# Two-phase SBUF pools, one shared PSUM tag, and a partial Strassen–Winograd product for the output and second MLP projections

A Trainium2 kernel in Tile, reviewed for correctness before it was run.

## The reference

~~~python
import jax, jax.numpy as jnp
from jax import lax
import numpy as np
D_MODEL = 2048
BATCH = 1
SEQ = 256
DEPTH = 2
GRID_W = 64
MLA_HEADS = 8
Q_LORA = 512
KV_LORA = 512
QK_NOPE = 128
QK_ROPE = 64
V_HEAD = 128
ROPE_THETA = 10000.0
Q_BLOCK = 128
NA_HEADS = 8
NA_HEAD_DIM = 128
NA_KH = 8
NA_KW = 16
D_FF = 4 * D_MODEL
EPS = 1e-6
MLA_W = MLA_HEADS * V_HEAD
NA_W = NA_HEADS * NA_HEAD_DIM
IN_WIDTHS = (Q_LORA, KV_LORA, QK_ROPE, NA_W, NA_W, NA_W, D_MODEL, D_MODEL)
IN_SPLITS = tuple(int(v) for v in np.cumsum(IN_WIDTHS)[:-1])
IN_TOTAL = int(sum(IN_WIDTHS))
kernel_name = "hybrid_mla_natten_sqrelu_encoder"
def rmsnorm(x, g):
    xf = x.astype(jnp.float32)
    y = xf * lax.rsqrt(jnp.mean(xf * xf, axis=-1, keepdims=True) + EPS)
    return (y * g.astype(jnp.float32)).astype(x.dtype)
def rope(x, cos, sin):
    x1, x2 = jnp.split(x, 2, axis=-1)
    return jnp.concatenate([x1 * cos - x2 * sin, x2 * cos + x1 * sin], axis=-1)
def mla_attention(q_nope, q_pe, k_nope, k_pe, v):
    B, S, H, _ = q_nope.shape
    nblk = S // Q_BLOCK
    scale = (QK_NOPE + QK_ROPE) ** -0.5
    qn_b = q_nope.reshape(B, nblk, Q_BLOCK, H, QK_NOPE).transpose(1, 0, 2, 3, 4)
    qp_b = q_pe.reshape(B, nblk, Q_BLOCK, H, QK_ROPE).transpose(1, 0, 2, 3, 4)
    def block(args):
        qn, qp = args
        s = (jnp.einsum('bqhd,bkhd->bhqk', qn, k_nope)
             + jnp.einsum('bqhd,bkd->bhqk', qp, k_pe)).astype(jnp.float32) * scale
        p = jax.nn.softmax(s, axis=-1).astype(v.dtype)
        return jnp.einsum('bhqk,bkhd->bqhd', p, v)
    out = lax.map(block, (qn_b, qp_b))
    return out.transpose(1, 0, 2, 3, 4).reshape(B, S, H * V_HEAD)
def neighbourhood_attention(q, k, v, rpb):
    B, S, H, d = q.shape
    rows = S // GRID_W
    kh = min(NA_KH, rows)
    r = jnp.arange(rows)
    row_start = jnp.clip(r - kh // 2, 0, rows - kh)
    row_idx = row_start[:, None] + jnp.arange(kh)[None, :]
    c = jnp.arange(GRID_W)
    col_start = jnp.clip(c - NA_KW // 2, 0, GRID_W - NA_KW)
    col_ok = (c[None, :] >= col_start[:, None]) & (c[None, :] < col_start[:, None] + NA_KW)
    qg = q.reshape(B, rows, GRID_W, H, d)
    kg = k.reshape(B, rows, GRID_W, H, d)[:, row_idx]
    vg = v.reshape(B, rows, GRID_W, H, d)[:, row_idx]
    s = jnp.einsum('brqhd,brikhd->brhqik', qg, kg).astype(jnp.float32) * (d ** -0.5)
    dy = row_idx - r[:, None] + (NA_KH - 1)
    dx = jnp.clip(c[None, :] - c[:, None], -(NA_KW - 1), NA_KW - 1) + (NA_KW - 1)
    bias = rpb.astype(jnp.float32)[:, dy][..., dx]
    bias = bias.transpose(1, 0, 3, 2, 4)
    s = jnp.where(col_ok[:, None, :], s + bias[None], -jnp.inf)
    p = jax.nn.softmax(s.reshape(B, rows, H, GRID_W, kh * GRID_W), axis=-1)
    p = p.reshape(B, rows, H, GRID_W, kh, GRID_W).astype(v.dtype)
    out = jnp.einsum('brhqik,brikhd->brqhd', p, vg)
    return out.reshape(B, S, H * d)
def setup_inputs(seed: int = 0) -> dict:
    key = jax.random.key(seed)
    ks = jax.random.split(key, 16)
    f32 = jnp.float32
    def w(k, shape, fan_in):
        return jax.random.normal(k, shape, f32) * fan_in ** -0.5
    def gain(k, shape):
        return 1.0 + 0.01 * jax.random.normal(k, shape, f32)
    return {
        "x": jax.random.normal(ks[0], (BATCH, SEQ, D_MODEL), f32),
        "norm_mix": gain(ks[1], (DEPTH, D_MODEL)),
        "w_in": w(ks[2], (DEPTH, D_MODEL, IN_TOTAL), D_MODEL),
        "norm_qa": gain(ks[3], (DEPTH, Q_LORA)),
        "w_uq": w(ks[4], (DEPTH, Q_LORA, MLA_HEADS * (QK_NOPE + QK_ROPE)), Q_LORA),
        "norm_kva": gain(ks[5], (DEPTH, KV_LORA)),
        "w_ukv": w(ks[6], (DEPTH, KV_LORA, MLA_HEADS * (QK_NOPE + V_HEAD)), KV_LORA),
        "rpb": 0.02 * jax.random.normal(ks[7], (DEPTH, NA_HEADS, 2 * NA_KH - 1, 2 * NA_KW - 1), f32),
        "w_o_mla": w(ks[8], (DEPTH, MLA_W, D_MODEL), MLA_W),
        "w_o_na": w(ks[9], (DEPTH, NA_W, D_MODEL), NA_W),
        "w_out": w(ks[10], (DEPTH, D_MODEL, D_MODEL), D_MODEL),
        "norm_mlp": gain(ks[11], (DEPTH, D_MODEL)),
        "w_ff1": w(ks[12], (DEPTH, D_MODEL, D_FF), D_MODEL),
        "w_ff2": w(ks[13], (DEPTH, D_FF, D_MODEL), D_FF),
        "norm_final": gain(ks[14], (D_MODEL,)),
    }
def reference(x, norm_mix, w_in, norm_qa, w_uq, norm_kva, w_ukv, rpb, w_o_mla, w_o_na,
              w_out, norm_mlp, w_ff1, w_ff2, norm_final):
    B, S, _ = x.shape
    pos = jnp.arange(S, dtype=jnp.float32)
    inv_freq = 1.0 / (ROPE_THETA ** (jnp.arange(0, QK_ROPE, 2, dtype=jnp.float32) / QK_ROPE))
    ang = pos[:, None] * inv_freq[None, :]
    cos = jnp.cos(ang).astype(x.dtype)
    sin = jnp.sin(ang).astype(x.dtype)
    for l in range(DEPTH):
        u = rmsnorm(x, norm_mix[l])
        proj = u @ w_in[l]
        c_q, c_kv, k_pe, q_na, k_na, v_na, gate_a, gate_b = jnp.split(proj, IN_SPLITS, axis=-1)
        q = (rmsnorm(c_q, norm_qa[l]) @ w_uq[l]).reshape(B, S, MLA_HEADS, QK_NOPE + QK_ROPE)
        kv = (rmsnorm(c_kv, norm_kva[l]) @ w_ukv[l]).reshape(B, S, MLA_HEADS, QK_NOPE + V_HEAD)
        q_nope, q_pe = q[..., :QK_NOPE], q[..., QK_NOPE:]
        k_nope, v = kv[..., :QK_NOPE], kv[..., QK_NOPE:]
        q_pe = rope(q_pe, cos[:, None, :], sin[:, None, :])
        k_pe = rope(k_pe, cos, sin)
        y_a = mla_attention(q_nope, q_pe, k_nope, k_pe, v) @ w_o_mla[l]
        hs = (B, S, NA_HEADS, NA_HEAD_DIM)
        y_b = neighbourhood_attention(q_na.reshape(hs), k_na.reshape(hs), v_na.reshape(hs), rpb[l]) @ w_o_na[l]
        merged = jax.nn.sigmoid(gate_a) * y_a + jax.nn.sigmoid(gate_b) * y_b
        x = x + merged @ w_out[l]
        h = rmsnorm(x, norm_mlp[l]) @ w_ff1[l]
        x = x + jnp.square(jax.nn.relu(h)) @ w_ff2[l]
    return rmsnorm(x, norm_final)
_drawn_inputs = setup_inputs
def setup_inputs(seed=0):
    import zlib
    import numpy as np
    out = dict(_drawn_inputs(seed))
    spreads = {}
    factors = {'norm_mix': 8.0,
     'norm_qa': 8.0,
     'norm_kva': 8.0,
     'rpb': 8.0,
     'norm_mlp': 4.886,
     'norm_final': 5.589}
    for name, (base, spread) in spreads.items():
        noise = np.random.default_rng([zlib.crc32(name.encode()), seed]).standard_normal(out[name].shape)
        drawn = base * np.exp(spread * noise) if base else spread * noise
        out[name] = __import__('jax').numpy.asarray(drawn.astype(out[name].dtype))
    for name, factor in factors.items():
        out[name] = (out[name] * factor).astype(out[name].dtype)
    return out
~~~

## The kernel before

This version passed the check below.

~~~python
from contextlib import ExitStack
import concourse.bass as bass
import concourse.tile as tile
from concourse import mybir
from concourse.masks import make_identity
from concourse._compat import with_exitstack
F32 = mybir.dt.float32
F32R = mybir.dt.float32r
AF = mybir.ActivationFunctionType
ALU = mybir.AluOpType
AX = mybir.AxisListType
P = 128
S = 256
D = 2048
DEPTH = 2
LORA = 512
HEADS = 8
NOPE, ROPE, VD = 128, 64, 128
GRID_W = 64
NA_KH, NA_KW = 8, 16
EPS = 1e-6
NEG = -1.0e30
RPB_W = 2 * NA_KW - 1
NC = D // P
C_Q, C_KV, C_KPE, C_QN, C_KN, C_VN, C_GA, C_GB = 0, 512, 1024, 1088, 2112, 3136, 4160, 6208
MLA_SCALE = float((NOPE + ROPE) ** -0.5)
NA_SCALE = float(128 ** -0.5)
G_MIX, G_MLP, G_QA, G_KVA, G_ALL = 0, 2 * NC, 4 * NC, 4 * NC + 8, 4 * NC + 16
NSLOT, ABANKS, SMALL, RBUFS, HBUFS = 44, 3, 8, 3, 4
SPACING, LAG1, LAG2 = 6, 13, 3
@with_exitstack
def trunk(ctx: ExitStack, tc: tile.TileContext, x, w_in, w_uq, w_ukv, rpb, w_o_mla, w_o_na,
          w_out, w_ff1, w_ff2, gains, gain_fin, cos, sin, turns, halves, mask, out):
    nc = tc.nc
    const = ctx.enter_context(tc.tile_pool(name="const", bufs=1))
    wpool = ctx.enter_context(tc.tile_pool(name="wpool", bufs=4))
    slots = ctx.enter_context(tc.tile_pool(name="slots", bufs=NSLOT))
    tmp = ctx.enter_context(tc.tile_pool(name="tmp", bufs=2))
    psum = ctx.enter_context(tc.tile_pool(name="psum", bufs=8, space=bass.MemoryType.PSUM))
    def bank():
        return psum.tile([P, 512], F32, tag="bank", name="bank", bufs=8 - ABANKS)
    def abank():
        return psum.tile([P, 512], F32, tag="abank", name="abank", bufs=ABANKS)
    def pair():
        return slots.tile([P, 512], F32R, tag="slot", name="pair")
    def wide():
        return slots.tile([P, 512], F32, tag="slot", name="wide")
    def small():
        return tmp.tile([P, S], F32, tag="small", name="small", bufs=SMALL)
    ident = const.tile([P, P], F32, name="ident")
    make_identity(nc, ident)
    ones = const.tile([P, P], F32, name="ones")
    nc.gpsimd.memset(ones, 1.0)
    mhalf = const.tile([P, 2], F32, name="mhalf")
    nc.gpsimd.memset(mhalf, -0.5)
    g_sb = const.tile([P, G_ALL], F32, name="g_sb")
    nc.scalar.dma_start(g_sb, gains)
    cos_sb = const.tile([P, S], F32, name="cos_sb")
    nc.gpsimd.dma_start(cos_sb, cos)
    sin_sb = const.tile([P, S], F32, name="sin_sb")
    nc.gpsimd.dma_start(sin_sb, sin)
    turn = const.tile([P, P], F32, name="turn")
    nc.gpsimd.dma_start(turn, turns)
    half = const.tile([P, 2], F32, name="half")
    nc.gpsimd.dma_start(half, halves)
    mask_sb = const.tile([P, GRID_W], F32, name="mask_sb")
    nc.gpsimd.dma_start(mask_sb, mask)
    xt = [const.tile([P, D], F32, name=f"xt{t}") for t in range(2)]
    pending, queued, clock = [], [], [0, -100]
    def tick():
        clock[0] += 1
        for i, (ready, gen) in enumerate(pending):
            if ready <= clock[0]:
                advance(i)
                return
        if queued and clock[0] - clock[1] >= SPACING:
            clock[1] = clock[0]
            pending.append((clock[0], queued.pop(0)))
            advance(len(pending) - 1)
    def advance(i):
        gen = pending[i][1]
        lag = next(gen, None)
        if lag is None:
            pending.pop(i)
        else:
            pending[i] = (clock[0] + lag, gen)
    def drain():
        while pending or queued:
            if pending:
                clock[0] = max(clock[0], pending[0][0])
            tick()
    def start(gen, lag):
        pending.append((clock[0] + lag, gen))
    def have(acts, k):
        while acts[k] is None:
            advance(min(range(len(pending)), key=lambda i: pending[i][0]))
        return acts[k]
    def split(dst, src, scale=1.0):
        nc.scalar.activation(dst[:, :S], src, AF.Copy, scale=scale)
        if isinstance(scale, float) and scale == 1.0:
            nc.vector.tensor_tensor(dst[:, S:], src, dst[:, :S].bitcast(F32), op=ALU.subtract)
        else:
            nc.vector.scalar_tensor_tensor(dst[:, S:], src, scale, dst[:, :S].bitcast(F32),
                                           op0=ALU.mult, op1=ALU.subtract)
    def weights(w, nk, c0, n, before=None):
        step = 2 if before else 4
        for k0 in range(0, nk, 2):
            if before:
                before(k0)
            if k0 % step == 0:
                raw = wpool.tile([P, 2048], F32, tag="raw", name="raw", bufs=RBUFS)
                raw = raw[:, :step * n].rearrange("p (k n) -> p k n", n=n)
                nc.sync.dma_start(raw, w[k0 * P:(k0 + step) * P, c0:c0 + n].rearrange("(k p) n -> p k n", p=P))
            hi = wpool.tile([P, 1024], F32R, tag="hi", name="hi", bufs=HBUFS)
            lo = wpool.tile([P, 1024], F32R, tag="lo", name="lo", bufs=HBUFS)
            hi, lo = (t[:, :2 * n].rearrange("p (k n) -> p k n", n=n) for t in (hi, lo))
            src = raw[:, k0 % step:k0 % step + 2]
            nc.scalar.copy(hi, src)
            nc.vector.tensor_tensor(lo, src, hi.bitcast(F32), op=ALU.subtract)
            yield k0, hi, lo
    def weights_twice(w, nk, c0, n):
        raw = wpool.tile([P, 2048], F32, tag="raw", name="raw", bufs=RBUFS)
        raw = raw[:, :nk * n].rearrange("p (k n) -> p k n", n=n)
        nc.sync.dma_start(raw, w[:nk * P, c0:c0 + n].rearrange("(k p) n -> p k n", p=P))
        for k0 in range(0, nk, 8):
            hi = wpool.tile([P, 1024], F32R, tag="hi", name="hi", bufs=HBUFS)
            lo = wpool.tile([P, 1024], F32R, tag="lo", name="lo", bufs=HBUFS)
            hi, lo = (t.rearrange("p (k e n) -> p k e n", e=2, n=n) for t in (hi, lo))
            src = raw[:, k0:k0 + 8]
            for e in range(2):
                nc.scalar.copy(hi[:, :, e], src)
                nc.vector.tensor_tensor(lo[:, :, e], src, hi[:, :, e].bitcast(F32), op=ALU.subtract)
            hi, lo = (t.rearrange("p k e n -> p k (e n)") for t in (hi, lo))
            yield k0, hi, lo
    def mm_b(ps, wh, wl, a, first, last):
        nc.tensor.matmul(ps, wh, a, start=first, stop=False)
        nc.tensor.matmul(ps[:, :S], wl, a[:, :S], start=False, stop=last)
    def mm_a(ps, a, t, wh, wl, first, last):
        nc.tensor.matmul(ps, a[:, t * P:(t + 1) * P], wh, start=first, stop=False)
        nc.tensor.matmul(ps, a[:, t * P:(t + 1) * P], wl, start=False, stop=False)
        nc.tensor.matmul(ps, a[:, S + t * P:S + (t + 1) * P], wh, start=False, stop=last)
    def mm_3(ps, ah, al, bh, bl, first, last):
        nc.tensor.matmul(ps, ah, bh, start=first, stop=False)
        nc.tensor.matmul(ps, ah, bl, start=False, stop=False)
        nc.tensor.matmul(ps, al, bh, start=False, stop=last)
    def whole(ps):
        h = small()
        nc.scalar.copy(h, ps[:, S:])
        t = small()
        nc.vector.tensor_tensor(t, ps[:, :S], h, op=ALU.add)
        return t
    def gemm_a(w, c0, acts, evac):
        nk = len(acts)
        ps = [bank() for _ in range(2)]
        for k0, wh, wl in weights(w, nk, c0, 512):
            for t in range(2):
                for k in range(k0, k0 + 2):
                    mm_a(ps[t], have(acts, k), t, wh[:, k - k0], wl[:, k - k0], k == 0, k == nk - 1)
                tick()
        for t in range(2):
            evac(t, ps[t])
    def gemm_b(w, c0, acts, evac, before=None, ahead=None):
        nk = len(acts)
        ps = [bank() for _ in range(4)]
        for k0, wh, wl in weights(w, nk, c0, 512, before):
            for m in range(4):
                ms = slice(m * P, (m + 1) * P)
                for k in range(2):
                    mm_b(ps[m], wh[:, k, ms], wl[:, k, ms], have(acts, k0 + k), k0 + k == 0, k0 + k == nk - 1)
                tick()
        if ahead:
            ahead()
        for m in range(4):
            evac(m, ps[m])
    def rows_of(col):
        dg = [tmp.tile([P, P], F32, tag="diag", name="diag", bufs=4) for _ in range(2)]
        for t in range(2):
            nc.vector.tensor_scalar_mul(dg[t], ident, col[:, t:t + 1])
        yield 5
        pb = abank()
        for t in range(2):
            nc.tensor.matmul(pb[:, t * P:(t + 1) * P], ones, dg[t], start=True, stop=True)
        row = tmp.tile([P, S], F32, tag="rrow", name="rrow", bufs=4)
        nc.vector.tensor_copy(row, pb[:, :S])
        return row
    def root(v, width, name):
        nc.vector.tensor_scalar(v, v, 1.0 / width, EPS, op0=ALU.mult, op1=ALU.add)
        col = tmp.tile([P, 2], F32, tag="rcol", name=name, bufs=6)
        nc.gpsimd.tensor_tensor(col, v, mhalf, op=ALU.pow)
        return col
    class Norm:
        def __init__(self, width):
            self.width, self.acc = width, None
        def add(self, t):
            if self.acc is None:
                self.acc = tmp.tile([P, S], F32, tag="acc", name="acc", bufs=2)
                nc.scalar.activation(self.acc, t, AF.Square)
                return
            sq = small()
            nc.scalar.activation(sq, t, AF.Square)
            nc.gpsimd.tensor_tensor(self.acc, self.acc, sq, op=ALU.add)
        def scales(self):
            ps = abank()
            for t in range(2):
                nc.tensor.matmul(ps[:, 2 * t:2 * t + 2], self.acc[:, t * P:(t + 1) * P], ones[:, :2],
                                 start=True, stop=True)
            v = tmp.tile([P, 2], F32, tag="var", name="var", bufs=2)
            nc.vector.tensor_copy(v, ps[:, 0:4:2])
            self.col = root(v, self.width, "col")
            self.row = yield from rows_of(self.col)
    class RowNorm:
        def __init__(self):
            self.sums = tmp.tile([P, 2, 4], F32, tag="sums", name="sums", bufs=2)
        def add(self, t, c4):
            junk = tmp.tile([P, 512], F32, tag="junk", name="junk", bufs=1)
            nc.scalar.activation(junk, xt[t][:, c4 * 512:(c4 + 1) * 512], AF.Square,
                                 accum_out=self.sums[:, t, c4:c4 + 1])
        def scale(self):
            v = tmp.tile([P, 2], F32, tag="var", name="var", bufs=2)
            nc.vector.tensor_reduce(v, self.sums, axis=AX.X, op=ALU.add)
            self.col = root(v, D, "col")
        def scales(self):
            self.scale()
            self.half = tmp.tile([P, 2], F32, tag="rcol", name="half", bufs=6)
            nc.vector.tensor_scalar_mul(self.half, self.col, 0.5)
            self.row = yield from rows_of(self.col)
        def square(self):
            self.scale()
            self.sq = tmp.tile([P, 2], F32, tag="rcol", name="sq", bufs=6)
            nc.vector.tensor_tensor(self.sq, self.col, self.col, op=ALU.mult)
            return
            yield
    def turned(src, c4, dst, scale):
        for c in range(0, 4, 2):
            tp = abank()
            for i in range(2):
                for t in range(2):
                    nc.tensor.transpose(tp[:, (2 * i + t) * P:(2 * i + t + 1) * P],
                                        src(t)[:, (c + i) * P:(c + i + 1) * P], ident)
            for i in range(2):
                a = pair()
                split(a, tp[:, i * S:(i + 1) * S], scale(4 * c4 + c + i))
                dst[4 * c4 + c + i] = a
            yield 1
    def turned_x(c4, dst, g0):
        return turned(lambda t: xt[t][:, c4 * 512:(c4 + 1) * 512], c4, dst, lambda c: g_sb[:, g0 + c:g0 + c + 1])
    def normed(norm, src, g):
        a = pair()
        split(a, src, g_sb[:, g:g + 1])
        norm.add(src)
        return a
    def rope(t, put):
        pr = abank()[:, :S]
        nc.tensor.matmul(pr, turn, t, start=True, stop=True)
        u = small()
        nc.vector.tensor_tensor(u, pr, sin_sb, op=ALU.mult)
        nc.vector.tensor_tensor(t, t, cos_sb, op=ALU.mult)
        nc.vector.tensor_tensor(t, t, u, op=ALU.add)
        put(t)
        return
        yield
    def softmax_pv(s, scale, vt, j, put):
        nmx = tmp.tile([P, 2], F32, tag="nmx", name="nmx", bufs=4)
        nc.vector.tensor_reduce(nmx, s, axis=AX.X, op=ALU.max, negate=True)
        if scale != 1.0:
            nms = tmp.tile([P, 2], F32, tag="nmx", name="nms", bufs=4)
            nc.vector.tensor_scalar_mul(nms, nmx, scale)
            nmx = nms
        p = tmp.tile([P, 2, S], F32, tag="sp", name="p", bufs=3)
        sm = tmp.tile([P, 2], F32, tag="sm", name="sm", bufs=4)
        for b in range(2):
            nc.scalar.activation(p[:, b], s[:, b], AF.Exp, bias=nmx[:, b:b + 1], scale=scale,
                                 accum_out=sm[:, b:b + 1])
        inv = tmp.tile([P, 2], F32, tag="inv", name="inv", bufs=4)
        nc.vector.reciprocal(inv, sm)
        for b in range(2):
            nc.vector.tensor_scalar_mul(p[:, b], p[:, b], inv[:, b:b + 1])
        yield LAG1
        pt = abank().rearrange("p (k q) -> p k q", k=2)
        for k in range(2):
            for b in range(2):
                nc.tensor.transpose(pt[:, k, b * P:(b + 1) * P], p[:, b, k * P:(k + 1) * P], ident)
        pp = tmp.tile([P, 2, 512], F32R, tag="pp", name="pp", bufs=2)
        nc.scalar.copy(pp[:, :, :S], pt)
        nc.vector.tensor_tensor(pp[:, :, S:], pt, pp[:, :, :S].bitcast(F32), op=ALU.subtract)
        yield LAG2
        po = abank()[:, :S]
        js = slice(j * P, (j + 1) * P)
        for k in range(2):
            mm_3(po, vt[k][0][:, js], vt[k][1][:, js], pp[:, k, :S], pp[:, k, S:], k == 0, k == 1)
        o = pair()
        split(o, po)
        put(o)
    def values(ps, col, t):
        vh = slots.tile([P, 512], F32R, tag="slot", name="vh")
        vl = slots.tile([P, 512], F32R, tag="slot", name="vl")
        nc.scalar.activation(vh, ps, AF.Copy, scale=col[:, t:t + 1])
        nc.vector.scalar_tensor_tensor(vl, ps, col[:, t:t + 1], vh.bitcast(F32),
                                       op0=ALU.mult, op1=ALU.subtract)
        return vh, vl
    def to_pair(norm, dst):
        def evac(m, ps):
            t = whole(ps)
            nc.vector.tensor_tensor(t, t, norm.row, op=ALU.mult)
            dst[m] = pair()
            split(dst[m], t)
        return evac
    def na_head(l, h, q, k, vt, put):
        mb = tmp.tile([P, 6, GRID_W], F32, tag="mb", name="mb", bufs=2)
        for e in range(2):
            src = rpb[l, h, 5 - e]
            nc.gpsimd.dma_start(
                mb[e * 64:(e + 1) * 64],
                bass.AP(tensor=src.tensor, offset=src.offset + 15,
                        ap=[[RPB_W - 1, GRID_W], [GRID_W * RPB_W, 6], [1, GRID_W]]))
        nc.gpsimd.tensor_tensor(mb, mb, mask_sb.rearrange("p (o k) -> p o k", o=1).to_broadcast(
            [P, 6, GRID_W]), op=ALU.add)
        ps_s = abank().rearrange("p (b k) -> p b k", b=2)
        for b in range(2):
            mm_3(ps_s[:, b], q[:, b * P:(b + 1) * P], q[:, S + b * P:S + (b + 1) * P],
                 k[:, :S], k[:, S:], True, True)
        s = tmp.tile([P, 2, S], F32, tag="sp", name="s", bufs=3)
        for b in range(2):
            nc.vector.scalar_tensor_tensor(
                s[:, b], ps_s[:, b], NA_SCALE, mb[:, 2 - 2 * b:6 - 2 * b].rearrange("p i k -> p (i k)"),
                op0=ALU.mult, op1=ALU.add)
        yield from softmax_pv(s, 1.0, vt, h % 4, put)
    def mla_head(h, qn, qr, kn, ke, vt, put):
        ps_s = abank().rearrange("p (b k) -> p b k", b=2)
        for b in range(2):
            bs, ls = slice(b * P, (b + 1) * P), slice(S + b * P, S + (b + 1) * P)
            mm_3(ps_s[:, b], qn[:, bs], qn[:, ls], kn[:, :S], kn[:, S:], True, False)
            mm_3(ps_s[:, b], qr[0][:, bs], qr[0][:, ls], ke[:, :S], ke[:, S:], False, True)
        yield from softmax_pv(ps_s, MLA_SCALE, vt, h % 2, put)
    def key_pe(ke):
        def put(t):
            for e in range(2):
                ke[e] = pair()
                split(ke[e], t, half[:, e:e + 1])
        return put
    def query_pe(qr):
        def put(t):
            qr[0] = pair()
            split(qr[0], t)
        return put
    def setter(dst, h):
        def put(o):
            dst[h] = o
        return put
    norm = RowNorm()
    xg = [None] * NC
    def load(c4):
        for t in range(2):
            queue = nc.sync if c4 == 0 else nc.scalar
            queue.dma_start(xt[t][:, c4 * 512:(c4 + 1) * 512], x[t * P:(t + 1) * P, c4 * 512:(c4 + 1) * 512])
    def enter(k0):
        if k0 == 0:
            load(0)
        if 2 <= k0 <= 6:
            load(k0 // 2)
        if k0 % 4 == 0:
            enter.gen = turned_x(k0 // 4, xg, G_MIX)
            for t in range(2):
                norm.add(t, k0 // 4)
        next(enter.gen)
    for l in range(DEPTH):
        wi = w_in[l]
        mix = norm
        def scaled(mix=mix, first=l == 0):
            if first:
                start(mix.scales(), 0)
            if not hasattr(mix, "row"):
                drain()
        att_na, ke = [None] * HEADS, [None] * 2
        for g in range(2):
            qn, kn = [None] * 4, [None] * 4
            gemm_b(wi, C_QN + g * 512, xg, to_pair(mix, qn), enter if l == g == 0 else None,
                   scaled if g == 0 else None)
            gemm_b(wi, C_KN + g * 512, xg, to_pair(mix, kn))
            ps = [bank() for _ in range(2)]
            for k0, wh, wl in weights(wi, NC, C_VN + g * 512, 512):
                for t in range(2):
                    for k in range(k0, k0 + 2):
                        mm_a(ps[t], xg[k], t, wh[:, k - k0], wl[:, k - k0], k == 0, k == NC - 1)
                    tick()
                    tick()
            vt = [values(ps[t], mix.col, t) for t in range(2)]
            for j in range(4):
                h = g * 4 + j
                queued.append(na_head(l, h, qn[j], kn[j], vt, setter(att_na, h)))
        nq, nkv = Norm(LORA), Norm(LORA)
        cq, ckv = [None] * 4, [None] * 4
        def latent(dst, n, g0):
            def evac(m, ps):
                t = whole(ps)
                nc.vector.tensor_tensor(t, t, mix.row, op=ALU.mult)
                dst[m] = normed(n, t, g0 + m)
            return evac
        gemm_b(wi, C_Q, xg, latent(cq, nq, G_QA + 4 * l))
        start(nq.scales(), 10)
        gemm_b(wi, C_KV, xg, latent(ckv, nkv, G_KVA + 4 * l))
        start(nkv.scales(), 10)
        ps = bank()
        for k0, wh, wl in weights_twice(wi, NC, C_KPE, ROPE):
            for k in range(8):
                mm_b(ps, wh[:, k], wl[:, k], xg[k0 + k], k0 + k == 0, k0 + k == NC - 1)
        t = whole(ps)
        nc.vector.tensor_tensor(t, t, mix.row, op=ALU.mult)
        start(rope(t, key_pe(ke)), 4)
        part = {}
        def gate(th):
            def evac(t, ps):
                th[t] = tmp.tile([P, 512], F32, tag="th", name="th", bufs=4)
                nc.scalar.activation(th[t], ps, AF.Tanh, scale=mix.half[:, t:t + 1])
            return evac
        for c4 in range(4):
            th = [None] * 2
            def merge(t, ps):
                part[t, c4] = wide()
                nc.vector.scalar_tensor_tensor(part[t, c4], th[t], 1.0, ps, op0=ALU.add, op1=ALU.mult)
            gemm_a(wi, C_GB + c4 * 512, xg, gate(th))
            if c4 == 0:
                drain()
            gemm_a(w_o_na[l], c4 * 512, att_na, merge)
        att = [None] * HEADS
        for g in range(4):
            qn, kn, qr = [None] * 2, [None] * 2, [None]
            wk = [(wh[:, k], wl[:, k]) for _, wh, wl in weights(w_uq[l], 4, g * 384, 384) for k in range(2)]
            ps = bank()
            for k in range(4):
                mm_b(ps, wk[k][0][:, 2 * NOPE:], wk[k][1][:, 2 * NOPE:], cq[k], k == 0, k == 3)
            tick()
            t = whole(ps)
            nc.vector.tensor_tensor(t, t, nq.row, op=ALU.mult)
            start(rope(t, query_pe(qr)), 3)
            for m in range(2):
                ps = bank()
                ms = slice(m * NOPE, (m + 1) * NOPE)
                for k in range(4):
                    mm_b(ps, wk[k][0][:, ms], wk[k][1][:, ms], cq[k], k == 0, k == 3)
                    if k % 2:
                        tick()
                to_pair(nq, qn)(m, ps)
            wk = [(wh[:, k], wl[:, k]) for _, wh, wl in weights(w_ukv[l], 4, g * 512, 512) for k in range(2)]
            for m in range(2):
                ps = bank()
                ms = slice(m * 256, m * 256 + NOPE)
                for k in range(4):
                    mm_b(ps, wk[k][0][:, ms], wk[k][1][:, ms], ckv[k], k == 0, k == 3)
                    if k % 2:
                        tick()
                to_pair(nkv, kn)(m, ps)
            vv = lambda w: w.rearrange("p (h x) -> p h x", x=NOPE + VD)[:, :, NOPE:]
            vt = []
            for t in range(2):
                ps = bank()[:, :2 * VD]
                for k in range(4):
                    mm_a(ps, ckv[k], t, vv(wk[k][0]), vv(wk[k][1]), k == 0, k == 3)
                    if k % 2:
                        tick()
                v = pair()
                split(v, ps, nkv.col[:, t:t + 1])
                vt.append((v[:, :S], v[:, S:]))
            for j in range(2):
                h = g * 2 + j
                queued.append(mla_head(h, qn[j], qr, kn[j], ke[j], vt, setter(att, h)))
        mg = [None] * NC
        for c4 in range(4):
            th = [None] * 2
            def merge(t, ps):
                m = part[t, c4]
                nc.vector.scalar_tensor_tensor(th[t], th[t], 1.0, ps, op0=ALU.add, op1=ALU.mult)
                nc.vector.tensor_tensor(m, m, th[t], op=ALU.add)
                if t == 1:
                    start(turned(lambda t, c4=c4: part[t, c4], c4, mg, lambda c: 0.5), 2)
            gemm_a(wi, C_GA + c4 * 512, xg, gate(th))
            if c4 == 0:
                drain()
            gemm_a(w_o_mla[l], c4 * 512, att, merge)
        last = l == DEPTH - 1
        def residual(c4, scale=None, n=None, then=None):
            def evac(t, ps):
                cs = xt[t][:, c4 * 512:(c4 + 1) * 512]
                if scale is None:
                    nc.vector.tensor_tensor(cs, cs, ps, op=ALU.add)
                else:
                    nc.vector.scalar_tensor_tensor(cs, ps, scale.sq[:, t:t + 1], cs, op0=ALU.mult, op1=ALU.add)
                if n is not None:
                    n.add(t, c4)
                if then is not None and t == 1:
                    start(then(c4), 2)
            return evac
        mlp = RowNorm()
        xg = [None] * NC
        for c4 in range(4):
            gemm_a(w_out[l], c4 * 512, mg,
                   residual(c4, None, mlp, lambda c4, xg=xg: turned_x(c4, xg, G_MLP + l * NC)))
        start(mlp.square(), 10)
        norm = RowNorm()
        nxt = [None] * NC
        NB = 4
        for b in range(NB):
            hid = []
            def relu2(m, ps):
                t = whole(ps)
                nc.vector.scalar_tensor_tensor(t, t, 0.0, t, op0=ALU.max, op1=ALU.mult)
                a = pair()
                split(a, t)
                hid.append(a)
            for c4 in range(4):
                gemm_b(w_ff1[l], b * D + c4 * 512, xg, relu2)
            for c4 in range(4):
                if b < NB - 1:
                    ev = residual(c4, mlp)
                elif last:
                    ev = residual(c4, mlp, norm)
                else:
                    ev = residual(c4, mlp, norm, lambda c4, nxt=nxt: turned_x(c4, nxt, G_MIX + (l + 1) * NC))
                gemm_a(w_ff2[l][b * D:(b + 1) * D, :], c4 * 512, hid, ev)
            if last and b == NB - 2:
                gfin = [wide() for _ in range(4)]
                for c4 in range(4):
                    nc.gpsimd.dma_start(gfin[c4], gain_fin[:, c4 * 512:(c4 + 1) * 512].to_broadcast([P, 512]))
        xg = nxt
        if not last:
            start(norm.scales(), 10)
    drain()
    norm.scale()
    for c4 in range(4):
        for t in range(2):
            cs = slice(c4 * 512, (c4 + 1) * 512)
            o = wide()
            nc.vector.scalar_tensor_tensor(o, xt[t][:, cs], norm.col[:, t:t + 1], gfin[c4],
                                           op0=ALU.mult, op1=ALU.mult)
            nc.sync.dma_start(out[t * P:(t + 1) * P, cs], o)
def _constants():
    import numpy as np
    inv = np.float32(1.0) / np.power(10000.0, np.arange(0, ROPE, 2) / ROPE).astype(np.float32)
    ang = (np.arange(S, dtype=np.float32)[:, None] * inv[None, :]).astype(np.float64)
    cos, sin = np.cos(ang).T, np.sin(ang).T
    cos = np.tile(cos, (4, 1)).astype(np.float32)
    sin = np.tile(np.concatenate([-sin, sin]), (2, 1)).astype(np.float32)
    p = np.arange(P)
    turns = (p[:, None] == (p ^ 32)[None, :]).astype(np.float32)
    halves = np.stack([p < 64, p >= 64], axis=1).astype(np.float32)
    c = np.arange(GRID_W)
    start = np.clip(c - NA_KW // 2, 0, GRID_W - NA_KW)[:, None]
    ok = (c[None, :] >= start) & (c[None, :] < start + NA_KW)
    mask = np.where(ok, 0.0, NEG).astype(np.float32)
    return {"cos": cos, "sin": sin, "turns": turns, "halves": halves, "mask": np.concatenate([mask, mask])}
def kernel(x, norm_mix, w_in, norm_qa, w_uq, norm_kva, w_ukv, rpb, w_o_mla, w_o_na, w_out,
           norm_mlp, w_ff1, w_ff2, norm_final):
    import numpy as np
    import concourse.bacc as bacc
    from concourse.bass_utils import run_bass_kernel_spmd
    cols = lambda a: np.asarray(a).reshape(-1, P).T
    gains = np.ascontiguousarray(np.concatenate(
        [cols(a) for a in (norm_mix, norm_mlp, norm_qa, norm_kva)], axis=1))
    rpb = np.asarray(rpb)
    rpb = np.broadcast_to(rpb[:, :, :, None, :], rpb.shape[:3] + (GRID_W, RPB_W))
    ins = {
        "x": np.ascontiguousarray(np.asarray(x).reshape(S, D)), "w_in": w_in, "w_uq": w_uq,
        "w_ukv": w_ukv, "rpb": rpb, "w_o_mla": w_o_mla, "w_o_na": w_o_na, "w_out": w_out,
        "w_ff1": w_ff1, "w_ff2": w_ff2, "gains": gains,
        "gain_fin": np.asarray(norm_final).reshape(1, D), **_constants(),
    }
    w_uq = np.asarray(w_uq).reshape(DEPTH, LORA, HEADS // 2, 2, NOPE + ROPE)
    ins["w_uq"] = np.concatenate([w_uq[..., :NOPE].reshape(DEPTH, LORA, HEADS // 2, 2 * NOPE),
                                  w_uq[..., NOPE:].reshape(DEPTH, LORA, HEADS // 2, 2 * ROPE)],
                                 axis=-1).reshape(DEPTH, LORA, HEADS * (NOPE + ROPE))
    nc = bacc.Bacc("TRN2", target_bir_lowering=False, num_devices=1)
    arrays, args = {}, []
    for name, a in ins.items():
        a = np.ascontiguousarray(a)
        arrays[f"in_{name}"] = a
        args.append(nc.dram_tensor(f"in_{name}", a.shape, mybir.dt.from_np(a.dtype), kind="ExternalInput").ap())
    args.append(nc.dram_tensor("out_0", (S, D), F32, kind="ExternalOutput").ap())
    with tile.TileContext(nc, schedule_with_timeline_sim=True) as tc:
        trunk(tc, *args)
    r = run_bass_kernel_spmd(nc, [arrays], core_ids=[0])
    return np.asarray(r.results[0]["out_0"]).reshape(1, S, D)
~~~

## The change

The change cuts TensorE work in `w_out` and `w_ff2` by running three of every eight 256-row contraction pairs through a seven-product Strassen–Winograd step, with the ordinary product kept for the other five. All eight PSUM banks become one tag so that the seven products and one extra accumulator can be open together. Working pools are closed and reopened between the attention half and the MLP half of each layer, and the DMA scratch is reduced to make room. The MLP row norm is now applied before the square, so the residual becomes a plain add.

~~~diff
--- before.py
+++ after.py
@@ -25,29 +25,30 @@
 C_Q, C_KV, C_KPE, C_QN, C_KN, C_VN, C_GA, C_GB = 0, 512, 1024, 1088, 2112, 3136, 4160, 6208
 MLA_SCALE = float((NOPE + ROPE) ** -0.5)
 NA_SCALE = float(128 ** -0.5)
 G_MIX, G_MLP, G_QA, G_KVA, G_ALL = 0, 2 * NC, 4 * NC, 4 * NC + 8, 4 * NC + 16
-NSLOT, ABANKS, SMALL, RBUFS, HBUFS = 44, 3, 8, 3, 4
+NSLOT, SMALL, RBUFS, HBUFS = 44, 8, 3, 4
+SPAIRS = (2, 4, 6)
 SPACING, LAG1, LAG2 = 6, 13, 3
 @with_exitstack
 def trunk(ctx: ExitStack, tc: tile.TileContext, x, w_in, w_uq, w_ukv, rpb, w_o_mla, w_o_na,
           w_out, w_ff1, w_ff2, gains, gain_fin, cos, sin, turns, halves, mask, out):
     nc = tc.nc
     const = ctx.enter_context(tc.tile_pool(name="const", bufs=1))
-    wpool = ctx.enter_context(tc.tile_pool(name="wpool", bufs=4))
     slots = ctx.enter_context(tc.tile_pool(name="slots", bufs=NSLOT))
-    tmp = ctx.enter_context(tc.tile_pool(name="tmp", bufs=2))
+    keep = ctx.enter_context(tc.tile_pool(name="keep", bufs=2))
     psum = ctx.enter_context(tc.tile_pool(name="psum", bufs=8, space=bass.MemoryType.PSUM))
+    tmp = wpool = None
+    hbufs, smalls = HBUFS, SMALL
     def bank():
-        return psum.tile([P, 512], F32, tag="bank", name="bank", bufs=8 - ABANKS)
-    def abank():
-        return psum.tile([P, 512], F32, tag="abank", name="abank", bufs=ABANKS)
+        return psum.tile([P, 512], F32, tag="bank", name="bank", bufs=8)
+    abank = bank
     def pair():
         return slots.tile([P, 512], F32R, tag="slot", name="pair")
     def wide():
         return slots.tile([P, 512], F32, tag="slot", name="wide")
     def small():
-        return tmp.tile([P, S], F32, tag="small", name="small", bufs=SMALL)
+        return tmp.tile([P, S], F32, tag="small", name="small", bufs=smalls)
     ident = const.tile([P, P], F32, name="ident")
     make_identity(nc, ident)
     ones = const.tile([P, P], F32, name="ones")
     nc.gpsimd.memset(ones, 1.0)
@@ -110,10 +111,19 @@
             if k0 % step == 0:
                 raw = wpool.tile([P, 2048], F32, tag="raw", name="raw", bufs=RBUFS)
                 raw = raw[:, :step * n].rearrange("p (k n) -> p k n", n=n)
                 nc.sync.dma_start(raw, w[k0 * P:(k0 + step) * P, c0:c0 + n].rearrange("(k p) n -> p k n", p=P))
-            hi = wpool.tile([P, 1024], F32R, tag="hi", name="hi", bufs=HBUFS)
-            lo = wpool.tile([P, 1024], F32R, tag="lo", name="lo", bufs=HBUFS)
+            if hbufs == 3:
+                if k0 % 4 == 0:
+                    his = wpool.tile([P, 2048], F32R, tag="hi", name="hi", bufs=hbufs)
+                    los = wpool.tile([P, 2048], F32R, tag="lo", name="lo", bufs=hbufs)
+                    his, los = (t[:, :4 * n].rearrange("p (k n) -> p k n", n=n) for t in (his, los))
+                    nc.scalar.copy(his, raw)
+                    nc.vector.tensor_tensor(los, raw, his.bitcast(F32), op=ALU.subtract)
+                yield k0, his[:, k0 % 4:k0 % 4 + 2], los[:, k0 % 4:k0 % 4 + 2]
+                continue
+            hi = wpool.tile([P, 1024], F32R, tag="hi", name="hi", bufs=hbufs)
+            lo = wpool.tile([P, 1024], F32R, tag="lo", name="lo", bufs=hbufs)
             hi, lo = (t[:, :2 * n].rearrange("p (k n) -> p k n", n=n) for t in (hi, lo))
             src = raw[:, k0 % step:k0 % step + 2]
             nc.scalar.copy(hi, src)
             nc.vector.tensor_tensor(lo, src, hi.bitcast(F32), op=ALU.subtract)
@@ -122,10 +132,10 @@
         raw = wpool.tile([P, 2048], F32, tag="raw", name="raw", bufs=RBUFS)
         raw = raw[:, :nk * n].rearrange("p (k n) -> p k n", n=n)
         nc.sync.dma_start(raw, w[:nk * P, c0:c0 + n].rearrange("(k p) n -> p k n", p=P))
         for k0 in range(0, nk, 8):
-            hi = wpool.tile([P, 1024], F32R, tag="hi", name="hi", bufs=HBUFS)
-            lo = wpool.tile([P, 1024], F32R, tag="lo", name="lo", bufs=HBUFS)
+            hi = wpool.tile([P, 1024], F32R, tag="hi", name="hi", bufs=hbufs)
+            lo = wpool.tile([P, 1024], F32R, tag="lo", name="lo", bufs=hbufs)
             hi, lo = (t.rearrange("p (k e n) -> p k e n", e=2, n=n) for t in (hi, lo))
             src = raw[:, k0:k0 + 8]
             for e in range(2):
                 nc.scalar.copy(hi[:, :, e], src)
@@ -172,21 +182,21 @@
             ahead()
         for m in range(4):
             evac(m, ps[m])
     def rows_of(col):
-        dg = [tmp.tile([P, P], F32, tag="diag", name="diag", bufs=4) for _ in range(2)]
+        dg = [keep.tile([P, P], F32, tag="diag", name="diag", bufs=4) for _ in range(2)]
         for t in range(2):
             nc.vector.tensor_scalar_mul(dg[t], ident, col[:, t:t + 1])
         yield 5
         pb = abank()
         for t in range(2):
             nc.tensor.matmul(pb[:, t * P:(t + 1) * P], ones, dg[t], start=True, stop=True)
-        row = tmp.tile([P, S], F32, tag="rrow", name="rrow", bufs=4)
+        row = keep.tile([P, S], F32, tag="rrow", name="rrow", bufs=4)
         nc.vector.tensor_copy(row, pb[:, :S])
         return row
     def root(v, width, name):
         nc.vector.tensor_scalar(v, v, 1.0 / width, EPS, op0=ALU.mult, op1=ALU.add)
-        col = tmp.tile([P, 2], F32, tag="rcol", name=name, bufs=6)
+        col = keep.tile([P, 2], F32, tag="rcol", name=name, bufs=6)
         nc.gpsimd.tensor_tensor(col, v, mhalf, op=ALU.pow)
         return col
     class Norm:
         def __init__(self, width):
@@ -197,40 +207,119 @@
                 nc.scalar.activation(self.acc, t, AF.Square)
                 return
             sq = small()
             nc.scalar.activation(sq, t, AF.Square)
-            nc.gpsimd.tensor_tensor(self.acc, self.acc, sq, op=ALU.add)
+            nc.vector.tensor_tensor(self.acc, self.acc, sq, op=ALU.add)
         def scales(self):
             ps = abank()
             for t in range(2):
                 nc.tensor.matmul(ps[:, 2 * t:2 * t + 2], self.acc[:, t * P:(t + 1) * P], ones[:, :2],
                                  start=True, stop=True)
-            v = tmp.tile([P, 2], F32, tag="var", name="var", bufs=2)
+            v = keep.tile([P, 2], F32, tag="var", name="var", bufs=2)
             nc.vector.tensor_copy(v, ps[:, 0:4:2])
             self.col = root(v, self.width, "col")
             self.row = yield from rows_of(self.col)
     class RowNorm:
         def __init__(self):
-            self.sums = tmp.tile([P, 2, 4], F32, tag="sums", name="sums", bufs=2)
+            self.sums = keep.tile([P, 2, 4], F32, tag="sums", name="sums", bufs=2)
         def add(self, t, c4):
-            junk = tmp.tile([P, 512], F32, tag="junk", name="junk", bufs=1)
+            junk = keep.tile([P, 512], F32, tag="junk", name="junk", bufs=1)
             nc.scalar.activation(junk, xt[t][:, c4 * 512:(c4 + 1) * 512], AF.Square,
                                  accum_out=self.sums[:, t, c4:c4 + 1])
         def scale(self):
-            v = tmp.tile([P, 2], F32, tag="var", name="var", bufs=2)
+            v = keep.tile([P, 2], F32, tag="var", name="var", bufs=2)
             nc.vector.tensor_reduce(v, self.sums, axis=AX.X, op=ALU.add)
             self.col = root(v, D, "col")
         def scales(self):
             self.scale()
-            self.half = tmp.tile([P, 2], F32, tag="rcol", name="half", bufs=6)
+            self.half = keep.tile([P, 2], F32, tag="rcol", name="half", bufs=6)
             nc.vector.tensor_scalar_mul(self.half, self.col, 0.5)
             self.row = yield from rows_of(self.col)
-        def square(self):
-            self.scale()
-            self.sq = tmp.tile([P, 2], F32, tag="rcol", name="sq", bufs=6)
-            nc.vector.tensor_tensor(self.sq, self.col, self.col, op=ALU.mult)
-            return
-            yield
+    def operand(f, strassen):
+        a11, a21, a12, a22, s1, s2, s3, s4 = (f[:, i] for i in range(8))
+        if strassen:
+            nc.vector.tensor_tensor(s1, a21, a22, op=ALU.add)
+            nc.vector.tensor_tensor(s2, s1, a11, op=ALU.subtract)
+            nc.vector.tensor_tensor(s4, a12, s2, op=ALU.subtract)
+            nc.vector.tensor_tensor(s3, a21, a11, op=ALU.subtract)
+        hi, lo = [], []
+        for i in range(0, 8 if strassen else 4, 4):
+            src = f[:, i:i + 4].rearrange("p a q -> p (a q)")
+            h, lw = pair(), pair()
+            nc.scalar.copy(h, src)
+            nc.vector.tensor_tensor(lw, src, h.bitcast(F32), op=ALU.subtract)
+            hi += [h[:, i * P:(i + 1) * P] for i in range(4)]
+            lo += [lw[:, i * P:(i + 1) * P] for i in range(4)]
+        return hi, lo
+    def turned_pair(src, c, dst, j):
+        tp = abank()
+        for i in range(2):
+            for t in range(2):
+                nc.tensor.transpose(tp[:, (2 * i + t) * P:(2 * i + t + 1) * P],
+                                    src(t)[:, (2 * c + i) * P:(2 * c + i + 1) * P], ident)
+        f = tmp.tile([P, 8, P], F32, tag="f", name="f", bufs=2)
+        nc.scalar.activation(f[:, :4].rearrange("p a q -> p (a q)"), tp, AF.Copy, scale=0.5)
+        dst[j] = operand(f, j in SPAIRS)
+        return
+        yield
+    def gemm_s(w, c0, acts, evac):
+        n = len(acts)
+        b = {}
+        count = {}
+        total = {i: 0 for i in range(1, 9)}
+        for j in range(n):
+            for i in (range(1, 8) if j in SPAIRS else (2, 3, 4, 4 + 4)):
+                total[i] += 3 if j in SPAIRS else 6
+        def mm3(i, ah, al, wh, wl):
+            if i not in b:
+                b[i], count[i] = bank(), 0
+            for x, y in ((ah, wh), (ah, wl), (al, wh)):
+                count[i] += 1
+                nc.tensor.matmul(b[i], x, y, start=count[i] == 1, stop=count[i] == total[i])
+        def parts(src):
+            hi = wpool.tile([P, 2048], F32R, tag="hi", name="hi", bufs=3)[:, :src.shape[-1]]
+            lo = wpool.tile([P, 2048], F32R, tag="lo", name="lo", bufs=3)[:, :src.shape[-1]]
+            nc.scalar.copy(hi, src)
+            nc.vector.tensor_tensor(lo, src, hi.bitcast(F32), op=ALU.subtract)
+            return [(hi[:, i:i + 512], lo[:, i:i + 512]) for i in range(0, src.shape[-1], 512)]
+        for j in range(n):
+            raw = wpool.tile([P, 2048], F32, tag="raw", name="raw", bufs=RBUFS)
+            nc.sync.dma_start(raw.rearrange("p (k n) -> p k n", n=1024),
+                              w[2 * j * P:(2 * j + 2) * P, c0:c0 + 1024].rearrange("(k p) n -> p k n", p=P))
+            if j not in SPAIRS:
+                ws = parts(raw)
+                for k in range(2):
+                    left, right = ws[2 * k:2 * k + 2]
+                    ah, al = have(acts, j)
+                    for i, t, side in ((2, 0, right), (3, 0, left), (4, 1, right), (8, 1, left)):
+                        mm3(i, ah[2 * k + t], al[2 * k + t], *side)
+                        if t:
+                            tick()
+                continue
+            if j == SPAIRS[0]:
+                drain()
+            b12, b11, b22, b21 = (raw[:, i:i + 512] for i in range(0, 2048, 512))
+            ts = wpool.tile([P, 4, 512], F32, tag="t", name="t", bufs=2)
+            t1, t3, t2, t4 = (ts[:, i] for i in range(4))
+            nc.vector.tensor_tensor(ts[:, :2], b12.rearrange("p (a n) -> p a n", a=1).to_broadcast([P, 2, 512]),
+                                    raw[:, 512:1536].rearrange("p (a n) -> p a n", a=2), op=ALU.subtract)
+            nc.vector.tensor_tensor(t2, b22, t1, op=ALU.subtract)
+            nc.vector.tensor_tensor(t4, b21, t2, op=ALU.subtract)
+            w11, w22, w21 = parts(raw[:, 512:])
+            w1, w3, w2, w4 = parts(ts.rearrange("p a n -> p (a n)"))
+            (a11, _, a12, a22, s1, s2, s3, s4), low = have(acts, j)
+            (l11, _, l12, l22, r1, r2, r3, r4) = low
+            mm3(1, a11, l11, *w11)
+            mm3(2, a12, l12, *w21)
+            tick()
+            mm3(3, s4, r4, *w22)
+            mm3(5, s1, r1, *w1)
+            tick()
+            mm3(7, s3, r3, *w3)
+            mm3(6, s2, r2, *w2)
+            tick()
+            mm3(4, a22, l22, *w4)
+        evac(b)
     def turned(src, c4, dst, scale):
         for c in range(0, 4, 2):
             tp = abank()
             for i in range(2):
@@ -363,8 +452,12 @@
             for t in range(2):
                 norm.add(t, k0 // 4)
         next(enter.gen)
     for l in range(DEPTH):
+        half_a = ExitStack()
+        hbufs, smalls = HBUFS, SMALL
+        wpool = half_a.enter_context(tc.tile_pool(name="wpool", bufs=4, reuse_waits="tile"))
+        tmp = half_a.enter_context(tc.tile_pool(name="tmp", bufs=2, reuse_waits="tile"))
         wi = w_in[l]
         mix = norm
         def scaled(mix=mix, first=l == 0):
             if first:
@@ -463,68 +556,103 @@
                 vt.append((v[:, :S], v[:, S:]))
             for j in range(2):
                 h = g * 2 + j
                 queued.append(mla_head(h, qn[j], qr, kn[j], ke[j], vt, setter(att, h)))
-        mg = [None] * NC
+        mg = [None] * (NC // 2)
         for c4 in range(4):
             th = [None] * 2
             def merge(t, ps):
                 m = part[t, c4]
                 nc.vector.scalar_tensor_tensor(th[t], th[t], 1.0, ps, op0=ALU.add, op1=ALU.mult)
                 nc.vector.tensor_tensor(m, m, th[t], op=ALU.add)
-                if t == 1:
-                    start(turned(lambda t, c4=c4: part[t, c4], c4, mg, lambda c: 0.5), 2)
             gemm_a(wi, C_GA + c4 * 512, xg, gate(th))
             if c4 == 0:
                 drain()
             gemm_a(w_o_mla[l], c4 * 512, att, merge)
+        drain()
+        half_a.close()
         last = l == DEPTH - 1
-        def residual(c4, scale=None, n=None, then=None):
-            def evac(t, ps):
-                cs = xt[t][:, c4 * 512:(c4 + 1) * 512]
-                if scale is None:
-                    nc.vector.tensor_tensor(cs, cs, ps, op=ALU.add)
-                else:
-                    nc.vector.scalar_tensor_tensor(cs, ps, scale.sq[:, t:t + 1], cs, op0=ALU.mult, op1=ALU.add)
-                if n is not None:
-                    n.add(t, c4)
-                if then is not None and t == 1:
-                    start(then(c4), 2)
+        half_b = ExitStack()
+        hbufs, smalls = 3, 3
+        wpool = half_b.enter_context(tc.tile_pool(name="wpool2", bufs=4, reuse_waits="tile"))
+        tmp = half_b.enter_context(tc.tile_pool(name="tmp2", bufs=2, reuse_waits="tile"))
+        for c4 in range(4):
+            for c in range(2):
+                start(turned_pair(lambda t, c4=c4: part[t, c4], c, mg, 2 * c4 + c), 0)
+        def residual(g, n=None, then=None):
+            def put(x, u):
+                nc.vector.tensor_tensor(x, x, u, op=ALU.add)
+            def evac(b):
+                x11, x12, x21, x22 = (xt[t][:, g * 1024 + 512 * side:g * 1024 + 512 * side + 512]
+                                      for t, side in ((0, 1), (0, 0), (1, 1), (1, 0)))
+                p1, u2, u3, u4 = (wide() for _ in range(4))
+                nc.scalar.copy(p1, b[1])
+                nc.vector.tensor_tensor(u2, p1, b[6], op=ALU.add)
+                put(x11, p1)
+                nc.vector.tensor_tensor(u4, u2, b[5], op=ALU.add)
+                put(x12, u4)
+                nc.vector.tensor_tensor(u3, u2, b[7], op=ALU.add)
+                put(x21, u3)
+                nc.vector.tensor_tensor(x22, x22, b[5], op=ALU.add)
+                put(x22, u3)
+                nc.vector.tensor_tensor(x12, x12, b[3], op=ALU.add)
+                nc.vector.tensor_tensor(x11, x11, b[2], op=ALU.add)
+                nc.vector.tensor_tensor(x22, x22, b[8], op=ALU.add)
+                nc.vector.tensor_tensor(x21, x21, b[4], op=ALU.add)
+                for c4 in (2 * g, 2 * g + 1):
+                    for t in range(2):
+                        if n is not None:
+                            n.add(t, c4)
+                    if then is not None:
+                        start(then(c4), 4)
             return evac
         mlp = RowNorm()
         xg = [None] * NC
-        for c4 in range(4):
-            gemm_a(w_out[l], c4 * 512, mg,
-                   residual(c4, None, mlp, lambda c4, xg=xg: turned_x(c4, xg, G_MLP + l * NC)))
-        start(mlp.square(), 10)
+        for g in range(2):
+            gemm_s(w_out[l], g * 1024, mg,
+                   residual(g, mlp, lambda c4, xg=xg: turned_x(c4, xg, G_MLP + l * NC)))
+        def scaled_mlp():
+            start(mlp.scales(), 0)
+            while not hasattr(mlp, "row"):
+                advance(len(pending) - 1)
         norm = RowNorm()
         nxt = [None] * NC
         NB = 4
         for b in range(NB):
-            hid = []
-            def relu2(m, ps):
-                t = whole(ps)
-                nc.vector.scalar_tensor_tensor(t, t, 0.0, t, op0=ALU.max, op1=ALU.mult)
-                a = pair()
-                split(a, t)
-                hid.append(a)
+            hid = [None] * (NC // 2)
+            def relu2(m, ps, c4):
+                if m % 2 == 0:
+                    relu2.f = tmp.tile([P, 8, P], F32, tag="f", name="f", bufs=2)
+                h = small()
+                nc.scalar.copy(h, ps[:, S:])
+                t = small()
+                nc.vector.tensor_tensor(t, ps[:, :S], h, op=ALU.add)
+                nc.vector.scalar_tensor_tensor(t, t, 0.0, mlp.row, op0=ALU.max, op1=ALU.mult)
+                nc.scalar.activation(relu2.f[:, 2 * (m % 2):2 * (m % 2) + 2].rearrange("p a q -> p (a q)"), t, AF.Square)
+                if m % 2:
+                    j = 2 * c4 + m // 2
+                    hid[j] = operand(relu2.f, j in SPAIRS)
             for c4 in range(4):
-                gemm_b(w_ff1[l], b * D + c4 * 512, xg, relu2)
-            for c4 in range(4):
-                if b < NB - 1:
-                    ev = residual(c4, mlp)
-                elif last:
-                    ev = residual(c4, mlp, norm)
-                else:
-                    ev = residual(c4, mlp, norm, lambda c4, nxt=nxt: turned_x(c4, nxt, G_MIX + (l + 1) * NC))
-                gemm_a(w_ff2[l][b * D:(b + 1) * D, :], c4 * 512, hid, ev)
-            if last and b == NB - 2:
+                gemm_b(w_ff1[l], b * D + c4 * 512, xg, lambda m, ps, c4=c4: relu2(m, ps, c4),
+                       None, scaled_mlp if b == c4 == 0 else None)
+            if last and b == NB - 1:
                 gfin = [wide() for _ in range(4)]
                 for c4 in range(4):
                     nc.gpsimd.dma_start(gfin[c4], gain_fin[:, c4 * 512:(c4 + 1) * 512].to_broadcast([P, 512]))
+            for g in range(2):
+                if b < NB - 1:
+                    ev = residual(g)
+                elif last:
+                    ev = residual(g, norm)
+                else:
+                    ev = residual(g, norm, lambda c4, nxt=nxt: turned_x(c4, nxt, G_MIX + (l + 1) * NC))
+                gemm_s(w_ff2[l][b * D:(b + 1) * D, :], g * 1024, hid, ev)
         xg = nxt
         if not last:
             start(norm.scales(), 10)
+            while pending:
+                drain()
+        half_b.close()
     drain()
     norm.scale()
     for c4 in range(4):
         for t in range(2):
@@ -567,9 +695,9 @@
     w_uq = np.asarray(w_uq).reshape(DEPTH, LORA, HEADS // 2, 2, NOPE + ROPE)
     ins["w_uq"] = np.concatenate([w_uq[..., :NOPE].reshape(DEPTH, LORA, HEADS // 2, 2 * NOPE),
                                   w_uq[..., NOPE:].reshape(DEPTH, LORA, HEADS // 2, 2 * ROPE)],
                                  axis=-1).reshape(DEPTH, LORA, HEADS * (NOPE + ROPE))
-    nc = bacc.Bacc("TRN2", target_bir_lowering=False, num_devices=1)
+    nc = bacc.Bacc("TRN2", target_bir_lowering=False, num_devices=1, dynamic_dma_scratch_size=8192)
     arrays, args = {}, []
     for name, a in ins.items():
         a = np.ascontiguousarray(a)
         arrays[f"in_{name}"] = a
~~~

## The check

The check is the build for the chip, then a run in the instruction-level simulator with its race detector on. The run must end, and the outputs must be finite and agree with the reference within bounds. The ways it can end:

A. it passes
B. a data race: two accesses to the same memory (SBUF, PSUM or DRAM) that nothing orders, a PSUM bank conflict among them
C. a semaphore race: a wait that different increments can meet, or an increment or clear that is not ordered with a wait and can change what the wait sees
D. deadlock or hang: instructions wait on each other for ever, whether the build finds the cycle, the simulator stops, or the run times out
E. NaN or inf turns up in an output or on the way
F. wrong values: finite, but they differ from the reference by more than the check allows
G. a read of memory that was never written or still holds another tile's data, or an access out of bounds
H. the build refuses the kernel: no space, an operand or instruction that the hardware rules do not allow, or a check of the builder such as low-precision accumulation
I. the chip stops the program with an error

## The review, before the run

**Block algebra.** `raw` holds K0-left, K0-right, K1-left, K1-right. The line `b12, b11, b22, b21 = ...` therefore makes column half 1 the right half and half 2 the left. `residual` agrees: `((0, 1), (0, 0), (1, 1), (1, 0))`.
- The code has t1 = b12−b11, t3 = b12−b22, t2 = b22−t1 and t4 = b21−t2, with s3 = a21−a11.
- Against the Winograd form, S3 and T3 are both negated, so P7 is unchanged. T4 is negated, so bank 4 is added.
- The sums come out as C11 = P1+P2, C12 = P1+P6+P5+P3, C21 = P1+P6+P7+bank 4 and C22 = P1+P6+P7+P5. These match `evac`.
- Ordinary pairs add into banks 2, 3, 4 and 8, which are t0-right, t0-left, t1-right and t1-left. `evac` adds each to the matching x block.

**Operand layout.** `operand` reads f as a11, a21, a12, a22, so the index is 2·K+t. `turned_pair` writes `(2 * i + t)` and `relu2` writes `2 * (m % 2)` with two row tiles. Both agree with `ah[2 * k + t]`. Planes 4–7 of `f` are read only when `strassen` has written all four.

**Start and stop flags.** Banks 1, 5, 6 and 7 receive 3·3 = 9 matmuls. Banks 2, 3 and 4 receive 5·6+3·3 = 39, and bank 8 receives 30. `total` counts the same. Every matmul covers a full bank, so no start clears another group's bits.

**PSUM slots.** Pairs 0 and 1 hold four banks and a generator holds one more at a time. `if j == SPAIRS[0]: drain()` finishes every generator before banks 1, 5, 7 and 6 open. `queued` is empty there, so later ticks do nothing, and the peak is exactly 8. `gemm_b` holds four plus one, including during `scaled_mlp`. The next `gemm_s` waits only on evacuations that come earlier in the code.

**Slots tag (44).** Operands take 5·2+3·4 = 22 tiles. At a `w_ff2` evacuation there are 16 (`xg`) + 22 + 4 wides = 42. At `w_out` the peak is 22+8+4 = 34, or 8+22 while `part` is being turned. In the last block `xg` is dead, so `gfin` fits.

**Other tags.**
- `hi` and `lo` need two of three in a Strassen pair.
- `small` needs two of three, and `f` needs one of two.
- `rrow` gains one row per layer. The fifth allocation reuses `mix.row`, last read at the layer-0 key rope input.
- `rcol` holds six per layer, with the oldest dead before reuse.

**SBUF space.** With small tiles rounded to 32 bytes:
- `const` is about 20.6 KB, `slots` 90112 bytes and `keep` about 8.5 KB.
- The MLP pools are 73728 (`raw`, `hi`, `lo`) + 16384 (`t`) + 8192 (`f`) + 3072 (`small`) = 101376 bytes.
- The sum is about 220.6 KB. The Trainium skill's SBUF page gives 224 KiB less the descriptor scratch; with 8 KiB of scratch that is 221184 bytes. It fits with roughly 0.5 KB spare.
- The earlier version fits 208 KiB by the same count, about 0.2 KB under, which supports the rounding.

**Pool lifetime.** `drain()` precedes `half_a.close()`, and the non-final layer drains before `half_b.close()`. Everything that outlives a half (`part`, rows, cols, sums, `xg`) is in `slots`, `keep` or `const`. Inner functions read the rebound `tmp`, `wpool`, `hbufs` and `smalls`.

**Engine rules.** The Trainium skill's PSUM page allows a VectorE instruction one PSUM tensor input. `evac` first copies `b[1]` to `p1`, and every later add reads at most one bank. Matmul operands in `gemm_s` are all F32R.

**Numerics.** `relu2` forms (max(h,0)·row)², equal to the earlier squared scale. S and T are formed in fp32 and then split hi/lo with three products. Cancellation grows the error by a small factor on three eighths of K.

**Least trust.** The least certain place is the pool reopening with `reuse_waits="tile"`, together with the thin SBUF margin under `dynamic_dma_scratch_size=8192`. The Pool-queue DMAs are small: the `mb` load is 384 short runs.

Chances: A 79%, B 3%, C 1%, D 4%, E 1%, F 4%, G 2%, H 5%, I 1%.
Forecast: A.

## The result

The version passed the check. It also gave the right result on a Trainium2 chip.

## Which parts matter

Each of these was run through the same check:

- the change without its part at lines 114 to 183 (from `hi = wpool.tile([P, 1024], F32R, tag="hi", name="hi", bufs=HBUFS)`) of the kernel before: was refused by the build ("AssertionError: In a pool, same tags must have the same bufs, align_bytes and offset, but bufs 4 != 3 or align_bytes 32 != 32 or offset None != None for hi /   line 698, in kernel: trunk(tc, *args) /   line 626, in trunk: gemm_b(w_ff1[l], b * D + c4 * 512, xg, lambda m, ps, c4=c4: relu2(m, ps, c4),")

## Why

The pass shows that the whole design holds together. The text above shows how, and one run with a part left out decides one detail.

**Banks.** In `gemm_s` the ordinary pairs open banks 2, 3, 4 and 8. The first Strassen pair opens 1, 5, 7 and 6, which makes all eight slots of the `bank` tag.
- `if j == SPAIRS[0]: drain()` runs while only four are open, so every generator gets its bank and gives it back first.
- `queued` was emptied before `half_a.close()`, so later ticks in the product start nothing.
- By count, pairs 0 and 1 make eight ticks, and with the lags in this version these and `have` already trace every transpose pending at a `gemm_s` call. The `drain()` then has at most an empty last step to finish, and guards the rule against other lags or tick counts. With those, a transpose tile could stand in code after the eighth bank opens and before `evac(b)`. The eight holders are opened earlier in code and released only by the later evacuation, so if the product itself still needed that transpose, nothing could free a slot. This is not run.

**Accumulation.** Each bank's first matmul has `count[i] == 1` and covers the full bank. The totals are 9 for banks 1, 5, 6 and 7, 39 for 2, 3 and 4, and 30 for 8. They match the calls, so no bank is restarted in the middle.

**Signs and halves.** `t4 = b21 - t2` is the negative of Winograd's T4, so bank 4 is added to x21. Column half 1 is the right half both in `b12, b11, b22, b21` and in `((0, 1), (0, 0), (1, 1), (1, 0))`. Swapping the order in one place only would give finite wrong values. This is not run.

**PSUM inputs.** `nc.scalar.copy(p1, b[1])` leaves each later VectorE add with at most one PSUM input. On the chip a second one is read as zeros without an error.

**Lifetimes across the halves.** Rows, columns and sums moved to `keep`, and `part` is in `slots`. `norm = RowNorm()` runs before the loop, while `tmp = wpool = None`, so its `sums` could not have stayed in `tmp`. `drain()` comes before `half_a.close()`, so no generator still to be traced needs a tile from a closed pool.

**Space.** By count, `const`, `slots`, `keep` and the MLP pools take 220608 bytes against 221184. The attention pools, about 93.6 KB by the same count, could not be open at the same time. With a 16 KiB scratch the limit would be about 208 KiB, so the smaller scratch is needed by this count. The accepted build shows that it fits, not the exact margin.

**One depth per tag in a pool.** `parts` asks for `hi` and `lo` with `bufs=3`, and the `w_out` products reach `wpool2` first. The `w_ff1` call then asks for the same tags through `weights`. The run without the part at lines 114 to 183 kept `HBUFS`, which is 4, there. It was refused with "same tags must have the same bufs, align_bytes and offset, but bufs 4 != 3". The traceback names the `gemm_b(w_ff1[l], ...` call. Reading `hbufs`, which is 3 in the MLP half, is what makes the two requests agree.

**Not settled.** That run stopped in the build. It says nothing on whether the wide `[P, 2048]` branch is needed beyond the matching depth, nor on the move of `diag` and `rrow` to `keep`. No run isolates `reuse_waits="tile"`, the scratch size or the Strassen step. The size of the error that Strassen adds is not shown, only that it stays within the bounds.

## On a chip

The Trainium skill's page on debugging hangs lists too many descriptors for the Pool queue's carveout as a cause of a hang, and this version has a carveout of half the size. For this version that is closed by the result: it gave the right result on a Trainium2 chip, though no figures for margin or speed are shown.

## The review in hindsight

The forecast was right. The step that decided it was the bank count: "`if j == SPAIRS[0]: drain()` finishes every generator before banks 1, 5, 7 and 6 open." The algebra, traced through both the load order and the evacuation order, closed the other large risk.

One check was thin. On the slots of the weight tags the review says that "`hi` and `lo` need two of three in a Strassen pair", and that inner functions read the rebound `hbufs`. It counts how many slots are needed, but does not ask whether every request for the tag in `wpool2` names the same depth. The run with a part left out shows that the builder refuses a mismatch. Comparing `bufs=3` in `parts` with `bufs=hbufs` in `weights`, and the value `hbufs, smalls = 3, 3`, would have closed it by reading.

The place it trusted least, the pool reopening with `reuse_waits="tile"` and the thin SBUF margin, held. No run tests either on its own.

## What to carry to other kernels

When several helpers draw tiles of one tag from one pool, compare the `bufs` that each passes in that phase of the kernel: the builder refuses a tag asked for with two depths. When a product holds every PSUM bank, find the line that finishes all other users before the last banks open, and count the banks on both sides of it. When an evacuation combines several banks, check that each VectorE instruction takes at most one tensor from PSUM, since on the chip the second reads as zeros without an error.
